# A change to a kernel

A Trainium2 kernel in raw Bass. Each change is traced through the code before it is run; then its result is given, and at the end why.

## The inputs

From the reference program:

~~~python
D_MODEL = 2048
BATCH = 1
SEQ = 512
DEPTH = 1
PLE_DIM = 256
MLA_HEADS = 8
QK_NOPE = 128
QK_ROPE = 64
V_HEAD = 128
Q_LORA = 512
KV_LORA = 256
ROPE_THETA = 10000.0
Q_BLOCK = 128
SGU_GROUPS = 8
SGU_GROUP_DIM = 128
CHUNK = 128
MLA_WIDTH = MLA_HEADS * V_HEAD
SGU_WIDTH = SGU_GROUPS * SGU_GROUP_DIM
MIX_WIDTH = MLA_WIDTH + SGU_WIDTH
OFF_CKV = Q_LORA
OFF_KR = Q_LORA + KV_LORA
OFF_U = OFF_KR + QK_ROPE
OFF_V = OFF_U + SGU_WIDTH
IN_COLS = OFF_V + SGU_WIDTH
PEER_HEADS = 8
PEER_KEYS = 128
PEER_QDIM = 256
PEER_TOPK = 16
N_EXPERTS = PEER_KEYS * PEER_KEYS
EPS = 1e-6
kernel_name = "hymba_mla_sgu_peer_ple_block"
_drawn_inputs = setup_inputs
def setup_inputs(seed: int = 0) -> dict:
    key = jax.random.key(seed)
    ks = iter(jax.random.split(key, 40))
    def nrm(shape, scale):
        return jax.random.normal(next(ks), shape, dtype=jnp.float32) * scale
    def gain(shape):
        return 1.0 + nrm(shape, 0.02)
    L = DEPTH
    x = nrm((BATCH, SEQ, D_MODEL), 1.0)
    p = nrm((DEPTH, BATCH, SEQ, PLE_DIM), 1.0)
    positions = (jax.random.randint(next(ks), (BATCH, 1), 0, 4096, dtype=jnp.int32)
                 + jnp.arange(SEQ, dtype=jnp.int32)[None, :])
    return {
        "x": x,
        "p": p,
        "positions": positions,
        "g_mix": gain((L, D_MODEL)),
        "w_in": nrm((L, D_MODEL, IN_COLS), D_MODEL ** -0.5),
        "g_cq": gain((L, Q_LORA)),
        "w_uq": nrm((L, Q_LORA, MLA_HEADS * (QK_NOPE + QK_ROPE)), Q_LORA ** -0.5),
        "g_ckv": gain((L, KV_LORA)),
        "w_ukv": nrm((L, KV_LORA, MLA_HEADS * (QK_NOPE + V_HEAD)), KV_LORA ** -0.5),
        "g_ln_sgu": gain((L, SGU_GROUPS, SGU_GROUP_DIM)),
        "b_ln_sgu": nrm((L, SGU_GROUPS, SGU_GROUP_DIM), 0.02),
        "w_sgu": nrm((L, SGU_GROUPS, CHUNK, CHUNK), CHUNK ** -0.5),
        "b_sgu": gain((L, SGU_GROUPS, CHUNK)),
        "g_out_attn": gain((L, MLA_WIDTH)),
        "g_out_sgu": gain((L, SGU_WIDTH)),
        "w_out": nrm((L, MIX_WIDTH, D_MODEL), MIX_WIDTH ** -0.5),
        "g_ffn": gain((L, D_MODEL)),
        "w_peer_q": nrm((L, D_MODEL, PEER_HEADS * PEER_QDIM), D_MODEL ** -0.5),
        "peer_k1": nrm((L, PEER_HEADS, PEER_KEYS, PEER_QDIM // 2), (PEER_QDIM // 2) ** -0.5),
        "peer_k2": nrm((L, PEER_HEADS, PEER_KEYS, PEER_QDIM // 2), (PEER_QDIM // 2) ** -0.5),
        "peer_u": nrm((L, N_EXPERTS, D_MODEL), D_MODEL ** -0.5),
        "peer_v": nrm((L, N_EXPERTS, D_MODEL), PEER_HEADS ** -0.5),
        "g_ple": gain((L, D_MODEL)),
        "w_ple_gate": nrm((L, D_MODEL, D_MODEL), D_MODEL ** -0.5),
        "w_ple_proj": nrm((L, PLE_DIM, D_MODEL), PLE_DIM ** -0.5),
        "g_final": gain((D_MODEL,)),
    }
def setup_inputs(seed=0):
    import zlib
    import numpy as np
    out = dict(_drawn_inputs(seed))
    spreads = {}
    factors = {'g_cq': 3.633,
     'g_ckv': 2.765,
     'g_ln_sgu': 23.554,
     'b_ln_sgu': 25.01,
     'b_sgu': 16.718,
     'g_out_attn': 10.805,
     'g_out_sgu': 11.006,
     'g_ffn': 10.756,
     'g_ple': 64.0,
     'g_final': 7.494}
    for name, (base, spread) in spreads.items():
        noise = np.random.default_rng([zlib.crc32(name.encode()), seed]).standard_normal(out[name].shape)
        drawn = base * np.exp(spread * noise) if base else spread * noise
        out[name] = __import__('jax').numpy.asarray(drawn.astype(out[name].dtype))
    for name, factor in factors.items():
        out[name] = (out[name] * factor).astype(out[name].dtype)
    return out
~~~

## The kernel

This version passes the check below. Parts that the changes do not touch are left out, as marked.

~~~python
import math
import concourse.bass as bass
from concourse import mybir
from contextlib import ExitStack, contextmanager
P = 128
T = 512
NT = T // P
D = 2048
KD = D // P
HEADS = 8
ROPE_D = 64
QL, KVL = 512, 256
KQ, KKV = QL // P, KVL // P
SGU_TILES = 8
# ... lines 15 to 27 stand in the diff
BACK = [0, 1, 2, 3]
WIDE = 2048 // GROUP
HEAD_U = 3
ROUTE_U = HEAD_U * HEADS
ADDS_FIRST = 132
FIRST_PICK, LAST_PICK = ROUTE_U + 4, KEYS - GROUP - 2
U_PICKS, LATE = 70, 4
FIRST_SLOT = 2
def u_step(c):
    if c > KEYS - GROUP:
        return 2 * (U_PICKS - LATE) + min(c - KEYS + GROUP, 2 * LATE)
    return (min(max(c, FIRST_PICK), LAST_PICK) - FIRST_PICK) * 2 * (U_PICKS - LATE) // (LAST_PICK - FIRST_PICK)
def v_step(g, q):
    slots = GROUP * (NGROUPS - 1) - FIRST_SLOT
    return 2 * U_PICKS + max(0, GROUP * g + q - FIRST_SLOT) * 2 * (PICKS - U_PICKS) // slots
ROW_AT, ROW_USED, ROW_TURN = [], [], []
for _j in range(PICKS):
    _at = _j % 3 if _j < U_PICKS - LATE else 2 if _j < U_PICKS else 3 + _j % 2
    ROW_USED.append(max([j for j in range(_j) if ROW_AT[j] == _at], default=-1))
    ROW_TURN.append(1 + ROW_AT.count(_at))
    ROW_AT.append(_at)
# ... lines 49 to 92 left out
class Steps:
    def __init__(self, eng, sem):
        self.eng, self.sem, self.base, self.k = eng, sem, 0, 0
    def did(self, ins):
        ins.then_inc(self.sem, 1)
        self.k += 1
    def settle(self):
        self.eng.wait_ge(self.sem, self.base + self.k)
# ... lines 101 to 108 left out
def trunk_layer(nc, a, stream, out, gates_dram, pre_dram):
    F, R, U32, I32 = mybir.dt.float32, mybir.dt.float32r, mybir.dt.uint32, mybir.dt.int32
    ACT = mybir.ActivationFunctionType
    ALU = mybir.AluOpType
    AX = mybir.AxisListType.X
    base = (nc.sbuf_base + 31) // 32 * 32
    KB = 1024
    def at(name, shape, dt, offset):
        return nc.alloc_sbuf_tensor_at(name, [P] + shape, dt, offset=base + offset)
    H0, A0, RING0, W0, M0, C0 = 0, 32 * KB, 96 * KB, 144 * KB, 176 * KB, 192 * KB
    hT = at("hT", [KD, T], F, H0)
# ... lines 120 to 149 left out
    rows = [at(f"rows{i}", [2, D], F, o) for i, o in enumerate((W0, W0 + 16 * KB, W0 + 32 * KB, A0, A0 + 16 * KB))]
    gain_row = at("gain_row", [D], F, W0 + 24 * KB)
    b_rep = at("b_rep", [KD, P], F, W0 + 16 * KB)
    b_early = at("b_early", [KD, T], F, A0)
    b_acc = at("b_acc", [KD, P], F, A0 + 48 * KB)
# ... lines 155 to 184 left out
    tmp = [at(f"tmp{i}", [T], F, C0 + 2 * KB * i) for i in range(2)]
    sq = [at(f"sq{i}", [T], F, C0 + (4 + 2 * i) * KB) for i in range(2)]
    gates_r = at("gates_r", [NT, P], F, C0)
    idx_d = at("idx_d", [NTD, P], U32, C0 + 2 * KB)
    idx_s = at("idx_s", [P], U32, C0 + 2 * KB + 1536)
    pre_in = [at(f"pre_in{i}", [TD], F, C0 + 2 * KB * i) for i in range(2)]
    gate_in = [at(f"gate_in{i}", [TD], F, C0 + 4 * KB + 1536 * i) for i in range(2)]
    ut = [at(f"ut{i}", [TD], F, C0 + 7 * KB + 1536 * i) for i in range(2)]
    ssum = at("ssum", [T], F, C0 + 8 * KB)
    rstd = at("rstd", [T], F, C0 + 10 * KB)
# ... lines 195 to 204 stand in the diff
    pick_w = at("pick_w", [P], F, C0 + 13 * KB + 512)
    ones = at("ones", [P], F, C0 + 14 * KB)
    gains = at("gains", [NGAINS], F, C0 + 14 * KB + 512)
    smax = at("smax", [32], F, C0 + 14 * KB + 864)
    nbias = at("nbias", [32], F, C0 + 14 * KB + 992)
    rsum = at("rsum", [32], F, C0 + 14 * KB + 1120)
    rinv = at("rinv", [32], F, C0 + 14 * KB + 1248)
    idx_e = at("idx_e", [P], U32, C0 + 14 * KB + 864)
    held = at("held", [1], F, C0 + 14 * KB + 1376)
    rtok = at("rtok", [NT], F, C0 + 14 * KB + 1408)
    tok_base = at("tok_base", [NT], F, C0 + 14 * KB + 1440)
    zeros = at("zeros", [256], F, H0 + 31 * KB)
    ctx = ExitStack()
    with ctx:
        ps = ctx.enter_context(nc.psum_tensor("ps", [P, 8, 512], F))
        def sem(name):
            return ctx.enter_context(nc.semaphore(name))
# ... lines 222 to 257 left out
        gates_added = [sem(f"gates_added{i}") for i in range(2)]
        gates_loaded = [sem(f"gates_loaded{i}") for i in range(2)]
        gelu_done, act_gated, act_whi, act_wlo, h_acc, h_seeded = (
            sem("gelu_done"), sem("act_gated"), sem("act_whi"), sem("act_wlo"), sem("h_acc"), sem("h_seeded"))
# ... lines 262 to 270 stand in the diff
        sig_done, h_gated = sem("sig_done"), sem("h_gated")
        row_summed, row_mean, row_root, row_diag, row_spread = (
            sem("row_summed"), sem("row_mean"), sem("row_root"), sem("row_diag"), sem("row_spread"))
        out_ready, out_stored = sem("out_ready"), sem("out_stored")
        block = ctx.enter_context(nc.Block())
        a_tok = ps[:, 0:4, :].rearrange("p b (c d) -> p (b c) d", c=4)
        def rstd_of(name):
            return {"cq": rstdL, "ckv": rstdL, "sgu": rstdB}.get(name, rstd)
# ... lines 279 to 294 left out
        def _(sp):
            def load(n, src, parity):
# ... lines 297 to 301 left out
                sp.dma_start(raw[parity][:, :], src).then_inc(raw_loaded[parity], 16)
            sp.dma_start(raw[0][:, 0:1024], stream["v"][0, :, 0:1024]).then_inc(first_loaded, 16)
            sp.dma_start(gains[:, :], a["gains"]).then_inc(gains_loaded, 16)
            for i in range(8):
                sp.dma_start(hT[:, 2 * i:2 * i + 2, :], a["x"][:, 2 * i:2 * i + 2, :]).then_inc(x_loaded[i], 16)
# ... lines 307 to 338 left out
            for c in range(KEYS - GROUP, KEYS):
                load(nu + c, stream["pu"][c, :, :], c % 2)
                if c == KEYS - GROUP:
                    for b in range(2):
                        sp.wait_ge(gates_added[b], 16 * NTD * TOPK * HEADS // 2)
                    sp.wait_ge(b_loaded, 32 * SETS)
# ... lines 345 to 379 left out
            for half in range(2):
                t = slice(256 * half, 256 * half + 256)
                for i in range(4):
                    sp.wait_ge(out_ready, 16 * half + 4 * i + 4)
                    sp.dma_start(out[:, 4 * i:4 * i + 4, t], hT[:, 4 * i:4 * i + 4, t]).then_inc(out_stored, 16)
            sp.wait_ge(out_stored, 16 * 8)
# ... lines 386 to 391 stand in the diff
                                    base=0, pattern=[[-1, P]], channel_multiplier=1).then_inc(causal_built, 1)
            for dst, src in ((ident[:, :], a["consts"][:, 0:128]), (iota[:, :], a["consts"][:, 128:128 + TOPK])):
                pool.dma_start(dst, src).then_inc(consts_loaded, 16)
            pool.dma_start(tok_base[:, :], a["consts"][:, 386:390]).then_inc(consts_loaded, 16)
            pool.wait_ge(act_lo, 8)
            pool.dma_start(wsT[:, :, :], a["ws"]).then_inc(rows_loaded, 16)
            pool.dma_start(sgu_rows[:, :, :, :].rearrange("p a b c -> p (a b c)"),
                           a["rows"].partition_broadcast(P)).then_inc(rows_loaded, 16)
# ... lines 400 to 409 left out
            fills = -(-KEYS * TD // 2048)
            for i in range(fills):
                if i >= 2:
                    pool.wait_ge(gates_zeroed[i % 2], 16 * (i // 2))
                w = min(2048, KEYS * TD - 2048 * i)
                pool.dma_start(blank[:, 2048 * i:2048 * i + w].rearrange("p (a b) -> p a b", b=256),
                               zeros[:, :].unsqueeze(1).to_broadcast([P, w // 256, 256])).then_inc(gates_zeroed[i % 2], 16)
# ... lines 417 to 424 left out
            for i in (3, 0, 1, 2):
                if i == 0:
                    pool.wait_ge(score_done, HEADS * NT)
                pool.dma_start(hT[:, 4 * i:4 * i + 4, :], a["x"][:, 4 * i:4 * i + 4, :]).then_inc(x_again, 16)
# ... lines 429 to 433 left out
            def add_gates(n):
                h, r = divmod(n, NTD * TOPK)
                t, k = divmod(r, TOPK)
                if r == 0:
                    pool.wait_ge(routed, h + 1)
                    if h >= 1:
                        pool.wait_ge(gates_added[(h - 1) % 2], 16 * NTD * TOPK * ((h + 1) // 2))
                c = h * TOPK + k
                m = min(P, TD - t * P)
                pool.indirect_dma_start(
                    out=gates_flat, out_offset=bass.IndirectOffsetOnAxis(ap=idx_d[0:m, t, c:c + 1], axis=0),
                    in_=gates_r[0:m, t, c:c + 1], in_offset=None, compute_op=ALU.add).then_inc(gates_added[h % 2], 16)
            added = ADDS_FIRST
# ... lines 447 to 463 stand in the diff
                nc.gpsimd.tensor_tensor(pre_in[b][:, :], pre_in[b][:, :], gate_in[b][:, :], ALU.mult).then_inc(act_gated, 1)
            for j in range(U_PICKS - LATE + 1):
                gather(j)
                if j >= 1:
                    for n in range(added, min(added + 4, HEADS * NTD * TOPK)):
                        add_gates(n)
                        added = n + 1
            assert added == HEADS * NTD * TOPK
            for c in range(GROUP):
                apply_gates(c, c % 2)
# ... lines 474 to 486 stand in the diff
            def hi(n, parity, used, late=0):
                if isinstance(n, int):
                    at_n = raw_at(n)
# ... lines 490 to 496 left out
            def square(name, k, src):
# ... lines 498 to 500 left out
                A(sq[k0(k) % 2][:, :], src, ACT.Square).then_inc(sq_ready, 1)
            def root(name):
                act.wait_ge(mean_ready, NORMS[name] + 1)
                dst = rstd_of(name)
                A(dst[:, :], dst[:, :], ACT.Sqrt).then_inc(root_ready, 1)
# ... lines 506 to 508 left out
            def gain_hi(name, k):
                A(aH[:, k, :], hT[:, k, :], ACT.Copy, scale=gain(name, k)).then_inc(act_hi, 1)
# ... lines 511 to 533 left out
            A(causalR[:, :], rstd[:, 0:P], ACT.Copy).then_inc(consts_ready, 1)
# ... lines 535 to 597 left out
            for s in range(2):
                n = S0["ukv"] + s
                hi(n + 1, (n + 1) % 2, CUM[n - 1])
                for m in range(8):
                    act.wait_ge(tile_done, CUM[n - 1] + m + 1)
                    dst = kT[:, m, :] if s == 0 else vA[:, m % 4, 512 * (m // 4):512 * (m // 4) + 512]
                    A(dst, ps[:, 4 + m % 4, :], ACT.Copy).then_inc(kv_copied, 1)
# ... lines 605 to 649 left out
            def mixed_square(i, j):
                act.wait_ge(h_mixed, 2 * i + j + 1)
                act.wait_ge(sq_added, N_SQ["ffn"] - 1 + 2 * i + j)
                A(sq[j][:, :], hT[:, 2 * i + j, :], ACT.Square).then_inc(sq_ready, 1)
# ... lines 654 to 707 left out
            for r in range(4):
                act.wait_ge(b_tok_done, r + 1)
                A(b_early[:, 4 * r:4 * r + 4, TA:T], ps[:, r, :].rearrange("p (a b) -> p a b", a=4), ACT.Copy).then_inc(b_tok_early, 1)
# ... lines 711 to 715 left out
            def weight_hi(c, j, b, src):
                act.wait_ge(act_gated, c + 1)
                A(actH[b][:, j, 0:TD], src[:, :], ACT.Copy).then_inc(act_whi, 1)
            u_beat(ROUTE_U, 0, nu + ROUTE_U, 0)
            gate_exps(HEADS - 1)
            for r in range(4):
                act.wait_ge(tok_done_h, r + 1)
                A(hT[:, 4 * r:4 * r + 4, TA:T], ps[:, r, :].rearrange("p (a b) -> p a b", a=4), ACT.Copy).then_inc(tok_copied, 1)
            u_beat(ROUTE_U + 1, 1, nu + ROUTE_U + 1, 0)
            def weigh_pick(j):
                act.wait_ge(dot_done, j + 1)
                if j < A_PICKS:
                    d, w, g = dots[:, j:j + 1], pick_w[:, j:j + 1], gates_r[:, NTD, j:j + 1]
                else:
                    i = j - A_PICKS
                    d, w, g = dots_b[:, i:i + 1], pick_wb[:, i:i + 1], gates_b[:, i:i + 1]
                A(d, d, ACT.Gelu_apprx_tanh).then_inc(dot_gelu, 1)
                act.wait_ge(dot_gelu, j + 1)
                if j == A_PICKS:
                    act.wait_ge(b_loaded, 32 * SETS)
                A(w, d, ACT.Copy, scale=g).then_inc(pick_weighed, 1)
# ... lines 737 to 745 stand in the diff
                    act.wait_ge(routed, HEADS)
                if 0 <= c - ROUTE_U - 6 < SETS:
                    bring_set(c - ROUTE_U - 6)
# ... lines 749 to 758 left out
            def seed(v):
                k = v % KD
                act.wait_ge(h_acc, v - 3)
                A(ps[:, 4 + k % 4, 0:TD], hT[:, k, 0:TD], ACT.Copy).then_inc(h_seeded, 1)
            def unload(v):
# ... lines 764 to 766 left out
                A(hT[:, k, 0:TD], ps[:, 4 + k % 4, 0:TD], ACT.Copy).then_inc(h_acc, 1)
# ... lines 768 to 772 left out
            def v_beat(g, q, b, m, i, tail=False):
                hi(nv + GROUP * g + q + 1, (q + 1) % 2, CUM[m + q - 1] + 4 * GROUP * i)
                turn(KD * g + 2 * q - 1)
                if isinstance(g, int) and (g, q) == (0, 0):
                    gelu(KEYS - 1, 1)
                    store_chunk(KEYS - 1, 1)
                    act.wait_ge(b_tok_early, 4)
                    A(b_tok[:, :, :], b_early[:, :, TA:T], ACT.Copy).then_inc(b_tok_ready, 1)
# ... lines 781 to 793 left out
            for q in range(GROUP):
                v_beat(g, q, 1, nv + GROUP * g, 0, tail=True)
                if q == 1:
                    for r in range(4):
                        act.wait_ge(back_done, r + 1)
                        A(hT[:, 4 * r:4 * r + 4, TA:T], ps[:, BACK[r], :].rearrange("p (a b) -> p a b", a=4),
                          ACT.Copy).then_inc(back_copied, 1)
                    act.wait_ge(back_copied, 4)
                if q == 5:
# ... lines 803 to 809 stand in the diff
                    gain_hi("ple", k)
            act.wait_ge(h_acc, 16 * g + KD)
            square("ple", KD - 1, hT[:, KD - 1, :])
            gain_hi("ple", KD - 1)
# ... lines 814 to 821 left out
            def gate_tile(i, j):
# ... lines 823 to 829 left out
                A(sq[j][:, :], hT[:, 2 * i + j, :], ACT.Square).then_inc(sq_ready, 1)
# ... lines 831 to 837 left out
            for half in range(2):
                t = slice(256 * half, 256 * half + 256)
                for j in range(2):
# ... lines 841 to 845 left out
                    A(sq[j][:, t], hT[:, 14 + j, t], ACT.Square).then_inc(sq_ready, 1)
                row_root_of(2 + half, slice(2 * half, 2 * half + 2))
        @block.vector
        def _(dve):
# ... lines 850 to 853 left out
            def lo(n, parity):
                dve.wait_ge(hi_ready, n + 1)
                src = raw[raw_at(n) if isinstance(n, int) else parity]
                V.tensor_tensor(wL[parity][:, :], src[:, :], wH[parity][:, :].bitcast(F), ALU.subtract).then_inc(lo_ready, 1)
            def add_square(name, k, first=False, par=None):
# ... lines 859 to 865 left out
                else:
                    dve.wait_ge(sq_added, n)
                    V.tensor_tensor(ssum[:, :], ssum[:, :], s[:, :], ALU.add).then_inc(sq_added, 1)
            def mean_of(name, width, bank):
                dst = rstd_of(name)
                dve.wait_ge(sum_done, NORMS[name] + 1)
                V.tensor_scalar(dst[:, :], ps[:, bank, :], 1.0 / width, EPS, ALU.mult, ALU.add).then_inc(mean_ready, 1)
            def row_mean_of(n, width, bank, t):
                dve.wait_ge(row_summed, n)
                V.tensor_scalar(rtok[:, t], ps[:, bank, t], 1.0 / width, EPS, ALU.mult, ALU.add).then_inc(row_mean, 1)
            def row_inverse(n, t, diag=diag):
# ... lines 877 to 880 left out
                V.tensor_tensor(diag[:, t, :], ident[:, :].unsqueeze(1).to_broadcast([P, count, P]),
                                rtok[:, t].unsqueeze(2).to_broadcast([P, count, P]), ALU.mult).then_inc(row_diag, 1)
            def inverse_root(name, width, bank):
                mean_of(name, width, bank)
                dst = rstd_of(name)
                dve.wait_ge(root_ready, NORMS[name] + 1)
                V.reciprocal(dst[:, :], dst[:, :]).then_inc(rstd_ready, 1)
                dve.wait_ge(rstd_ready, NORMS[name] + 1)
            def gain_lo(name, k):
                dve.wait_ge(act_hi, N_SC[name] + k + 1)
                V.scalar_tensor_tensor(aL[:, k, :], hT[:, k, :], gain(name, k), aH[:, k, :].bitcast(F),
                                       ALU.mult, ALU.subtract).then_inc(act_lo, 1)
# ... lines 893 to 924 left out
            def layer_norm(t):
# ... lines 926 to 943 left out
                V.tensor_tensor(v, v, sgu_rows[:, 2, :, :].rearrange("p a b -> p (a b)"), ALU.add).then_inc(v_ready, 1)
            for j in range(7):
# ... lines 946 to 950 left out
                V.tensor_tensor(cT[:, j, :], ps[:, 6 + j % 2, :], rstd[:, :], ALU.mult).then_inc(c_copied, 1)
                if j < 4:
                    add_square("cq", j, first=j == 0)
            def angle(dst, quarter):
# ... lines 955 to 960 left out
                src = tmp[0]
                for part in two_pi_parts():
                    st.did(V.scalar_tensor_tensor(dst[:, :], tmp[1][:, :], -part, src[:, :], ALU.mult, ALU.add))
                    st.settle()
                    src = dst
                st.did(V.tensor_scalar(dst[:, :], dst[:, :], quarter * 2 * PI, PI_BELOW, ALU.add, ALU.min))
                st.settle()
                V.tensor_scalar(dst[:, :], dst[:, :], -PI_BELOW, None, ALU.max).then_inc(angle_ready, 1)
            def scale_latent(name, k0, count):
                for k in range(count):
                    V.scalar_tensor_tensor(cT[:, k0 + k, :], cT[:, k0 + k, :], gain(name, k), rstdL[:, :],
                                           ALU.mult, ALU.mult).then_inc(c_scaled, 1)
            for m in range(8):
# ... lines 974 to 1000 left out
                V.tensor_tensor(mixT[:, 8 + m, :], ps[:, 4 + m % 2, :], rstd[:, :], ALU.mult).then_inc(u_scaled, 1)
            for s in range(3):
# ... lines 1003 to 1009 left out
                for g in range(4 * s, 4 * s + 4):
# ... lines 1011 to 1021 left out
                    V.tensor_tensor(mixT[:, 8 + g, :], mixT[:, 8 + g, :], tmp[g % 2][:, :], ALU.mult).then_inc(sgu_ready, 1)
# ... lines 1023 to 1025 left out
            def rope(j, src, dst):
# ... lines 1027 to 1030 left out
                V.tensor_tensor(dst, tmp[0][:, :], tmp[1][:, :], ALU.add).then_inc(rope_ready, 1)
# ... lines 1032 to 1054 left out
            def attn_low(h):
                dve.wait_ge(attn_hi, h + 1)
                V.scalar_tensor_tensor(aL[:, h, :], mixT[:, h, :], gain("attn", h), aH[:, h, :].bitcast(F),
                                       ALU.mult, ALU.subtract).then_inc(attn_lo, 1)
            ITEMS = HEADS * NT
            for n in range(ITEMS + 1):
                if n == 8:
                    lo(S0["out"] + 1, 1)
                if n < ITEMS:
# ... lines 1064 to 1067 left out
                    V.tensor_scalar(nbias[:, n:n + 1], smax[:, n:n + 1], -SCALE, None, ALU.mult).then_inc(nbias_ready, 1)
                if n >= 1:
# ... lines 1070 to 1074 left out
                    V.tensor_scalar(prob[m % 2][:, 0:w], prob[m % 2][:, 0:w], rinv[:, m:m + 1], None, ALU.mult).then_inc(p_ready, 1)
# ... lines 1076 to 1079 left out
                if 0 <= n - 9 < SGU_TILES:
                    g = n - 9
                    V.scalar_tensor_tensor(mixT[:, 8 + g, :], mixT[:, 8 + g, :], gain("sgu", g), rstdB[:, :],
                                           ALU.mult, ALU.mult).then_inc(sgu_scaled, 1)
# ... lines 1084 to 1103 left out
            def residual(i, j, split=True):
# ... lines 1105 to 1107 left out
                V.tensor_tensor(tmp[j][:, :], ps[:, 2 + j, :], rstdB[:, :], ALU.mult).then_inc(mix_scaled, 1)
                dve.wait_ge(mix_scaled, 2 * i + j + 1)
                V.tensor_tensor(tmp[j][:, :], tmp[j][:, :], ps[:, j, :], ALU.add).then_inc(mix_summed, 1)
                dve.wait_ge(mix_summed, 2 * i + j + 1)
                V.tensor_tensor(hT[:, 2 * i + j, :], hT[:, 2 * i + j, :], tmp[j][:, :], ALU.add).then_inc(h_mixed, 1)
# ... lines 1113 to 1179 left out
            def pair_indices(h):
# ... lines 1181 to 1186 left out
                V.tensor_tensor(gate_e[:, :, :], best[:, :, :], best[:, :, 0:1].to_broadcast([P, NT, TOPK]),
                                ALU.subtract).then_inc(gate_sub, 1)
                st.settle()
                st.did(V.tensor_single_scalar(best_k[:, 0, :, :], best_at[:, :, :], 4, ALU.logical_shift_right))
                st.did(V.tensor_single_scalar(best_k[:, 1, :, :], best_at[:, :, :], 15, ALU.bitwise_and))
                st.settle()
                st.did(V.tensor_copy(best_kf[:, :, :, :], best_k[:, :, :, :]))
                st.settle()
            def index_of(s):
                m3 = match[:, :, :, :].rearrange("p t a b -> p (t a) b")
                st.did(V.tensor_tensor(m3, iota[:, 0:TOPK].unsqueeze(1).to_broadcast([P, NT * TOPK, TOPK]),
                                       best_kf[:, s, :, :].rearrange("p t k -> p (t k)").unsqueeze(2)
                                       .to_broadcast([P, NT * TOPK, TOPK]), ALU.is_equal))
                st.settle()
                st.did(V.tensor_tensor(match[:, :, :, :], match[:, :, :, :],
                                       top_atf[:, s, :, :].unsqueeze(2).to_broadcast([P, NT, TOPK, TOPK]), ALU.mult))
                st.settle()
                st.did(V.tensor_reduce(one_of[:, s, :, :], match[:, :, :, :], AX, ALU.add))
                st.settle()
            def route_head(h):
                index_of(1)
                expert = one_of[:, 0, :, :]
                st.did(V.scalar_tensor_tensor(expert, expert, float(KEYS), one_of[:, 1, :, :], ALU.mult, ALU.add))
                st.settle()
                st.did(V.tensor_copy(idx_s[:, bass.ts(h, TOPK)], one_of[:, 0, NTD, :]))
                st.did(V.tensor_copy(idx_e[:, bass.ts(h, TOPK)], one_of[:, 0, NTD - 1, :]))
                st.did(V.scalar_tensor_tensor(idx_d[:, :, bass.ts(h, TOPK)], one_of[:, 0, 0:NTD, :], float(TD),
                                              tok_base[:, 0:NTD].unsqueeze(2).to_broadcast([P, NTD, TOPK]), ALU.mult, ALU.add))
                dve.wait_ge(gate_exp, h + 1)
                st.did(V.reduce_sum(gate_sum[:, :], gate_e[:, :, :], AX))
                st.settle()
                st.did(V.reciprocal(gate_inv[:, :], gate_sum[:, :]))
                st.settle()
                V.tensor_tensor(gates_r[:, :, bass.ts(h, TOPK)], gate_e[:, :, :],
                                gate_inv[:, :].unsqueeze(2).to_broadcast([P, NT, TOPK]), ALU.mult).then_inc(routed, 1)
                dve.wait_ge(routed, h + 1)
            def scale_chunk(uc, b, tiles):
                dve.wait_ge(tile_done, tiles)
                if not (isinstance(uc, int) and uc < 2):
# ... lines 1226 to 1239 stand in the diff
                uc = HEAD_U * h
                at_n = lambda j: CUM[m + j] + 2 * HS * i
                if not first:
                    scale_chunk(uc - 1, chunk_at(b, -1), at_n(-1))
# ... lines 1244 to 1288 left out
            dve.wait_ge(tok_copied, 4)
            V.scalar_tensor_tensor(a_tok, hT[:, :, TA:T], rtok[:, NTD:NTD + 1],
                                   gain_row[:, :].rearrange("p (a b) -> p a b", a=KD), ALU.mult, ALU.mult).then_inc(a_tok_ready, 1)
            dve.wait_ge(a_tok_ready, 1)
# ... lines 1293 to 1298 stand in the diff
                else:
                    act_of, d = b_tok[:, :, :], dots_b[:, j - A_PICKS:j - A_PICKS + 1]
                r3 = rows[ROW_AT[j]][:, 0, :].rearrange("p (a b) -> p a b", a=KD)
# ... lines 1302 to 1307 stand in the diff
                if j < A_PICKS:
                    V.scalar_tensor_tensor(hT[:, :, TA:T], v3, pick_w[:, j:j + 1], hT[:, :, TA:T],
                                           ALU.mult, ALU.add).then_inc(pick_done, 1)
                elif j == A_PICKS:
                    V.tensor_scalar(b_acc[:, :, :], v3, pick_wb[:, 0:1], None, ALU.mult).then_inc(pick_done, 1)
                else:
                    V.scalar_tensor_tensor(b_acc[:, :, :], v3, pick_wb[:, j - A_PICKS:j - A_PICKS + 1], b_acc[:, :, :],
                                           ALU.mult, ALU.add).then_inc(pick_done, 1)
# ... lines 1316 to 1320 left out
            def weight_lo(c, j, b, src):
                dve.wait_ge(act_whi, c + 1)
                V.tensor_tensor(actL[b][:, j, 0:TD], src[:, :], actH[b][:, j, 0:TD].bitcast(F), ALU.subtract).then_inc(act_wlo, 1)
            def accumulate(k, tiles):
                dve.wait_ge(tile_done, tiles)
                h = hT[:, k, 0:TD]
                V.tensor_tensor(h, h, ps[:, 4 + k % 4, 0:TD], ALU.add).then_inc(h_acc, 1)
# ... lines 1328 to 1369 left out
            for q in range(GROUP):
# ... lines 1371 to 1375 left out
                    dve.wait_ge(p_hi, 1)
                    V.tensor_tensor(pL[:, :, :], pRaw[:, :, :], pH[:, :, :].bitcast(F), ALU.subtract).then_inc(p_lo, 1)
                if q == 0:
                    dve.wait_ge(h_acc, 16 * g)
# ... lines 1380 to 1388 stand in the diff
            accumulate(15, CUM[nv + GROUP * NGROUPS - 1])
            square_split(14)
            square_split(15)
            lo(S0["proj"] + 1, 1)
# ... lines 1393 to 1395 left out
            def gated(i, j, first=False):
# ... lines 1397 to 1403 left out
                V.tensor_tensor(tmp[j][:, :], ps[:, j, :], rstd[:, :], ALU.mult).then_inc(g_scaled, 1)
                dve.wait_ge(sig_done, m + 1)
                st.did(V.tensor_tensor(tmp[j][:, :], tmp[j][:, :], projT[:, m, :], ALU.mult))
                st.settle()
                V.tensor_tensor(hT[:, m, :], hT[:, m, :], tmp[j][:, :], ALU.add).then_inc(h_gated, 1)
# ... lines 1409 to 1416 left out
            def half_scaled(half, j):
# ... lines 1418 to 1420 left out
                V.tensor_tensor(tmp[j][:, t], ps[:, 2 * half + j, t], rstd[:, t], ALU.mult).then_inc(g_scaled, 1)
            def half_gated(half, j):
# ... lines 1423 to 1425 left out
                st.did(V.tensor_tensor(tmp[j][:, t], tmp[j][:, t], projT[:, 14 + j, t], ALU.mult))
                st.settle()
                V.tensor_tensor(hT[:, 14 + j, t], hT[:, 14 + j, t], tmp[j][:, t], ALU.add).then_inc(h_gated, 1)
            def half_square(half, j):
# ... lines 1430 to 1433 left out
                V.tensor_tensor(ssum[:, t], ssum[:, t], sq[j][:, t], ALU.add).then_inc(sq_added, 1)
            def final(half, tiles):
# ... lines 1436 to 1438 left out
                for k in tiles:
                    V.scalar_tensor_tensor(hT[:, k, t], hT[:, k, t], gain("final", k), ps[:, 7 - half, t],
                                           ALU.mult, ALU.mult).then_inc(out_ready, 1)
# ... lines 1442 to 1462 left out
        def _(pe):
            mm = nc.tensor.matmul
# ... lines 1465 to 1468 left out
            def norm_sum(name, bank):
                pe.wait_ge(sq_added, N_SQ[name] + {"cq": 4, "ckv": 2, "sgu": 8, "attn": 8}.get(name, 16))
                mm(ps[:, bank, :], ones[:, :], ssum[:, :], start=True, stop=True).then_inc(sum_done, 1)
# ... lines 1472 to 1550 left out
            def swap(j, src):
                mm(ps[:, 2 + j % 2, :], perm[:, :], src, start=True, stop=True).then_inc(swap_done, 1)
# ... lines 1553 to 1607 left out
            for n in range(ITEMS + 3):
                if n < ITEMS:
# ... lines 1610 to 1621 left out
                    mm(ps[:, n % 3, t], identR[:, :], causalR[:, :], start=False, stop=True).then_inc(score_done, 1)
# ... lines 1623 to 1694 left out
            def head_slots(h, b, first=False, last=False):
# ... lines 1696 to 1707 left out
                for s in range(1, HEAD_U):
                    if last and s == HEAD_U - 1:
                        pe.wait_ge(rep_ready, 1)
                        pe.wait_ge(pq_copied, 2 * HEADS)
                        pe.wait_ge(tops_done, HEADS - 1)
                        for k in range(KD):
                            ins = nc.tensor.transpose(ps[:, k // 4, (k % 4) * P:(k % 4 + 1) * P], b_rep[:, k, :], ident[:, :])
                            if k % 4 == 3:
                                ins.then_inc(b_tok_done, 1)
# ... lines 1717 to 1725 left out
            for k in range(KD):
                if k % 4 == 0:
                    pe.wait_ge(b_tok_early, k // 4 + 1)
                ins = nc.tensor.transpose(ps[:, k // 4, (k % 4) * P:(k % 4 + 1) * P], hT[:, k, TA:T], ident[:, :])
# ... lines 1730 to 1735 left out
            def v_slot(n, parity, g, q, b, first=False):
                seeded = 0 < g < NGROUPS - 1
                pe.wait_ge(lo_ready, n + 1)
                for m in range(2):
# ... lines 1740 to 1749 left out
                    for c in range(GROUP):
# ... lines 1751 to 1753 left out
                        ins = three(ps[:, 4 + k % 4, 0:TD], wH[parity][:, w], wL[parity][:, w], actH[b][:, c, 0:TD], actL[b][:, c, 0:TD],
# ... lines 1755 to 1764 left out
            for q in range(GROUP):
                v_slot(nv + GROUP * (NGROUPS - 1) + q, q % 2, NGROUPS - 1, q, 1)
                if q == 0:
                    pe.wait_ge(pick_done, PICKS)
                    for k in range(KD):
                        ins = nc.tensor.transpose(ps[:, BACK[k // 4], (k % 4) * P:(k % 4 + 1) * P], hT[:, k, TA:T], ident[:, :])
# ... lines 1771 to 1780 stand in the diff
                n = S0["proj"] + s
                pe.wait_ge(lo_ready, n + 1)
                for m in range(8):
# ... lines 1784 to 1791 left out
                if s == 0:
                    pe.wait_ge(back_copied, 4)
# ... lines 1794 to 1819 left out
def kernel(**inputs):
# ... lines 1821 to 1836 left out
    arrays = {
# ... lines 1838 to 1840 left out
        "gains": np.concatenate([cols(v[k].reshape(-1)) for k in ("g_mix", "g_ffn", "g_ple", "g_final", "g_out_attn", "g_out_sgu", "g_cq", "g_ckv")], axis=1),
        "rows": np.concatenate([v[k].reshape(1, 1024) for k in ("b_sgu", "g_ln_sgu", "b_ln_sgu")], axis=1),
        "ws": v["w_sgu"][0].transpose(2, 0, 1),
        "keys": np.stack([v["peer_k1"][0], v["peer_k2"][0]], axis=1).transpose(3, 0, 1, 2),
        "s_v": w_in[:, off_v:].reshape(4, 4, P, 2, 512).transpose(3, 0, 2, 1, 4).reshape(8, P, 2048),
        "s_u": tiles(w_in[:, off_u:off_v]),
        "s_c": tiles(np.concatenate([w_in[:, :off_kr], kr, kr], axis=1)),
        "s_uq": wide(np.concatenate([uq[:, :, :128].reshape(QL, -1), uq[:, :, 128:].reshape(QL, -1)], axis=1), 512),
        "s_ukv": wide(np.concatenate([ukv[:, :, :128].reshape(KVL, -1), ukv[:, :, 128:].reshape(KVL, -1)], axis=1), 1024),
        "s_out": tiles(v["w_out"][0]),
        "s_pq": tiles(v["w_peer_q"][0]),
# ... lines 1852 to 1857 stand in the diff
    }
    half = ROPE_D // 2
    consts = np.zeros((P, 390), np.float32)
    consts[:, 0:128] = np.eye(P, dtype=np.float32)
# ... lines 1862 to 1875 left out
    gates = nc.dram_tensor("gates", (KEYS * KEYS, TD), mybir.dt.float32, kind="Internal").ap()
    out = nc.dram_tensor("out", (P, KD, T), mybir.dt.float32, kind="ExternalOutput").ap()
    pre = nc.dram_tensor("pre", (KEYS, P, TD), mybir.dt.float32, kind="Internal").ap()
# ... lines 1879 to 1881 left out
~~~

## The check

Each version is built for the chip and then run in the instruction-level simulator with its race detector on. The run must end, and the outputs must be finite and agree with the reference within bounds. A version can fail by a data race, a semaphore race, a deadlock, NaN or inf, wrong values, a read of memory that it has not written, or a refusal by the build. The simulator fills memory that was never written with NaN and refuses most reads of bytes that still belong to an earlier tile.

## Change 1, to the kernel above

~~~diff
--- before.py
+++ after.py
@@ -15,13 +15,14 @@
 TOPK = 16
 KEYS = 128
 EPS = 1e-6
-BT = 32
+BT = 42
 TA = T - P
 TD = TA - BT
 NTD = NT - 1
 SETS = P // BT
 A_PICKS = HEADS * TOPK
-B_PICKS = A_PICKS // SETS
+B_PICKS = -(-A_PICKS // SETS)
+SPAN = SETS * BT
 PICKS = A_PICKS + B_PICKS
 GROUP = 8
 NGROUPS = KEYS // GROUP
@@ -195,10 +196,11 @@
     ident = at("ident", [P], F, C0 + 12 * KB)
     iota = at("iota", [TOPK], F, C0 + 12 * KB + 512)
     idx_b = at("idx_b", [B_PICKS], U32, C0 + 12 * KB + 576)
-    gates_b = at("gates_b", [B_PICKS], F, C0 + 14 * KB + 1472)
-    dots_b = at("dots_b", [B_PICKS], F, C0 + 12 * KB + 704)
-    pick_wb = at("pick_wb", [B_PICKS], F, C0 + 14 * KB + 1600)
-    sel = at("sel", [BT], F, C0 + 14 * KB + 1728)
+    idx_b_clear = at("idx_b_clear", [B_PICKS], F, C0 + 12 * KB + 576)
+    gates_b = at("gates_b", [B_PICKS], F, C0 + 12 * KB + 768)
+    dots_b = at("dots_b", [B_PICKS], F, C0 + 14 * KB + 1472)
+    pick_wb = at("pick_wb", [B_PICKS], F, C0 + 14 * KB + 1664)
+    sel = at("sel", [BT], F, C0 + 14 * KB + 864)
     identR = at("identR", [P], R, C0 + 13 * KB)
     causalR = at("causalR", [P], R, C0 + 13 * KB + 512)
     dots = at("dots", [P], F, C0 + 13 * KB)
@@ -262,9 +264,10 @@
         gain_row_loaded, tok_done_h, tok_copied, a_tok_ready = (
             sem("gain_row_loaded"), sem("tok_done_h"), sem("tok_copied"), sem("a_tok_ready"))
         row_landed = [sem(f"row_landed{i}") for i in range(5)]
+        v_row_landed = [sem(f"v_row_landed{i}") for i in range(2)]
         dot_done, dot_gelu, pick_weighed, pick_done = sem("dot_done"), sem("dot_gelu"), sem("pick_weighed"), sem("pick_done")
-        b_loaded, rep_ready, b_tok_done, b_tok_early, b_tok_ready = (
-            sem("b_loaded"), sem("rep_ready"), sem("b_tok_done"), sem("b_tok_early"), sem("b_tok_ready"))
+        b_cleared, b_loaded, rep_ready, b_tok_done, b_tok_early, b_tok_ready = (
+            sem("b_cleared"), sem("b_loaded"), sem("rep_ready"), sem("b_tok_done"), sem("b_tok_early"), sem("b_tok_ready"))
         sel_ready, b_sum_done, b_added = sem("sel_ready"), sem("b_sum_done"), sem("b_added")
         back_done, back_copied = sem("back_done"), sem("back_copied")
         p_loaded, p_hi, p_lo, proj_copied = sem("p_loaded"), sem("p_hi"), sem("p_lo"), sem("proj_copied")
@@ -386,6 +389,8 @@
         @block.gpsimd
         def _(pool):
             nc.gpsimd.memset(ones[:, :], 1.0).then_inc(ones_ready, 1)
+            nc.gpsimd.memset(idx_b_clear[:, :], 0.0).then_inc(b_cleared, 1)
+            nc.gpsimd.memset(gates_b[:, :], 0.0).then_inc(b_cleared, 1)
             nc.gpsimd.memset(rstd[:, 0:P], 0.0).then_inc(pool_step, 1)
             pool.wait_ge(pool_step, 1)
             nc.gpsimd.affine_select(out=rstd[:, 0:P], in_=rstd[:, 0:P], compare_op=ALU.is_ge, fill=-1e30,
@@ -447,17 +452,30 @@
             for n in range(added):
                 add_gates(n)
             pool.wait_ge(a_tok_ready, 1)
+            def ids_of(j):
+                return idx_s[:, j:j + 1] if j < A_PICKS else idx_b[:, j - A_PICKS:j - A_PICKS + 1]
             def gather(j):
+                if ROW_USED[j] >= 0:
+                    pool.wait_ge(pick_done, ROW_USED[j] + 1)
+                pool.indirect_dma_start(
+                    out=rows[ROW_AT[j]][:, :, :].rearrange("p a d -> p (a d)"), out_offset=None, in_=a["uv_rows"],
+                    in_offset=bass.IndirectOffsetOnAxis(ap=ids_of(j), axis=0)).then_inc(row_landed[ROW_AT[j]], 16)
+            def gather_u(j):
                 if j == U_PICKS:
                     pool.wait_ge(b_tok_ready, 1)
                 if j == A_PICKS:
                     pool.wait_ge(b_loaded, 32 * SETS)
                 if ROW_USED[j] >= 0:
+                    pool.wait_ge(dot_done, ROW_USED[j] + 1)
+                pool.indirect_dma_start(
+                    out=rows[ROW_AT[j]][:, 0, :], out_offset=None, in_=a["u_rows"],
+                    in_offset=bass.IndirectOffsetOnAxis(ap=ids_of(j), axis=0)).then_inc(row_landed[ROW_AT[j]], 16)
+            def gather_v(j):
+                if ROW_USED[j] >= 0:
                     pool.wait_ge(pick_done, ROW_USED[j] + 1)
-                ids = idx_s[:, j:j + 1] if j < A_PICKS else idx_b[:, j - A_PICKS:j - A_PICKS + 1]
                 pool.indirect_dma_start(
-                    out=rows[ROW_AT[j]][:, :, :].rearrange("p a d -> p (a d)"), out_offset=None, in_=a["uv_rows"],
-                    in_offset=bass.IndirectOffsetOnAxis(ap=ids, axis=0)).then_inc(row_landed[ROW_AT[j]], 16)
+                    out=rows[ROW_AT[j]][:, 1, :], out_offset=None, in_=a["v_rows"],
+                    in_offset=bass.IndirectOffsetOnAxis(ap=ids_of(j), axis=0)).then_inc(v_row_landed[ROW_AT[j] - 3], 16)
             def apply_gates(c, b):
                 pool.wait_ge(pre_loaded[b], (c - b) * 8 + 16)
                 pool.wait_ge(gates_loaded[b], (c - b) * 8 + 16)
@@ -474,13 +492,17 @@
                 if c % 2 == 0 and U_PICKS - LATE + 1 + c // 2 < U_PICKS:
                     gather(U_PICKS - LATE + 1 + c // 2)
             for j in range(U_PICKS, U_PICKS + 2):
-                gather(j)
+                gather_u(j)
+                gather_v(j)
             for g in range(NGROUPS - 1):
                 for q in range(GROUP):
                     apply_gates(GROUP * (g + 1) + q, q % 2)
                     for o in range(v_step(g, q), v_step(g, q + 1)):
-                        if o % 2 == 1 and o // 2 + 2 < PICKS:
-                            gather(o // 2 + 2)
+                        if o // 2 + 2 < PICKS:
+                            if o % 2 == 0:
+                                gather_u(o // 2 + 2)
+                            else:
+                                gather_v(o // 2 + 2)
         @block.scalar
         def _(act):
             A = nc.scalar.activation
@@ -737,9 +759,12 @@
             at_b = TD - (NTD - 1) * P
             def bring_set(i):
                 dst = slice(i * BT, (i + 1) * BT)
-                src = slice(i * B_PICKS, (i + 1) * B_PICKS)
-                act.dma_start(idx_b[dst, :], idx_e[at_b:P, src]).then_inc(b_loaded, 16)
-                act.dma_start(gates_b[dst, :], gates_r[at_b:P, NTD - 1, src]).then_inc(b_loaded, 16)
+                src = slice(i * B_PICKS, min((i + 1) * B_PICKS, A_PICKS))
+                n = src.stop - src.start
+                if i == 0:
+                    act.wait_ge(b_cleared, 2)
+                act.dma_start(idx_b[dst, 0:n], idx_e[at_b:P, src]).then_inc(b_loaded, 16)
+                act.dma_start(gates_b[dst, 0:n], gates_r[at_b:P, NTD - 1, src]).then_inc(b_loaded, 16)
             for c in range(ROUTE_U + 2, KEYS - GROUP):
                 u_beat(c, c % 2, nu + c, 0)
                 if c == ROUTE_U + 6:
@@ -803,7 +828,7 @@
                     act.wait_ge(p_loaded, 16)
                     A(pH[:, :, :], pRaw[:, :, :], ACT.Copy).then_inc(p_hi, 1)
                 if q == 2:
-                    act.wait_ge(b_added, 1)
+                    act.wait_ge(b_added, 2)
                 for k in ((), (), (0, 1, 2, 3, 4))[q] if q < 3 else (2 * q - 1, 2 * q):
                     act.wait_ge(h_acc, 16 * g + k + 1)
                     square("ple", k, hT[:, k, :])
@@ -1226,14 +1251,14 @@
                     dve.wait_ge(pre_stored[b], (uc - b) * 8)
                 V.tensor_tensor(ut[b][:, :], ps[:, 6 + b, 0:TD], rstd[:, 0:TD], ALU.mult).then_inc(chunk_scaled, 1)
             def spread_tokens():
-                r4 = b_rep[:, :, :].rearrange("p k (r t) -> p k r t", t=BT)
+                r4 = b_rep[:, :, 0:SPAN].rearrange("p k (r t) -> p k r t", t=BT)
+                if SPAN < P:
+                    st.did(V.tensor_scalar(b_rep[:, :, SPAN:P], hT[:, :, TD:TD + P - SPAN], 0.0, None, ALU.mult))
                 st.did(V.tensor_tensor(r4, hT[:, :, TD:TA].unsqueeze(2).to_broadcast([P, KD, SETS, BT]),
                                        gains[:, GAINS["ffn"]:GAINS["ffn"] + KD].unsqueeze(2).unsqueeze(3)
                                        .to_broadcast([P, KD, SETS, BT]), ALU.mult))
-                V.tensor_reduce(sel[:, :], ident[:, :].rearrange("p (r t) -> p t r", t=BT), AX, ALU.add).then_inc(sel_ready, 1)
-                st.settle()
-                r3 = b_rep[:, :, :].rearrange("p k (r t) -> p (k r) t", t=BT)
-                V.tensor_tensor(r3, r3, rstd[:, TD:TA].unsqueeze(1).to_broadcast([P, KD * SETS, BT]), ALU.mult).then_inc(rep_ready, 1)
+                st.settle()
+                V.tensor_tensor(r4, r4, rstd[:, TD:TA].unsqueeze(1).unsqueeze(2).to_broadcast([P, KD, SETS, BT]), ALU.mult).then_inc(rep_ready, 1)
             HS = 2 + HEAD_U
             def retrieve(h, b, i, m, first=False):
                 n = S0["head"] + HS * h
@@ -1293,6 +1318,8 @@
             def dot(j):
                 dve.wait_ge(row_landed[ROW_AT[j]], 16 * ROW_TURN[j])
                 if j == A_PICKS:
+                    dve.wait_ge(b_loaded, 32 * SETS)
+                    V.tensor_reduce(sel[:, :], ident[:, 0:SPAN].rearrange("p (r t) -> p t r", t=BT), AX, ALU.add).then_inc(sel_ready, 1)
                     dve.wait_ge(b_tok_ready, 1)
                 if j < A_PICKS:
                     act_of, d = a_tok, dots[:, j:j + 1]
@@ -1302,6 +1329,8 @@
                 V.scalar_tensor_tensor(r3, r3, 1.0, act_of, ALU.mult, ALU.mult, accum_out=d).then_inc(dot_done, 1)
             def add_row(j):
                 dve.wait_ge(pick_weighed, j + 1)
+                if j >= U_PICKS:
+                    dve.wait_ge(v_row_landed[ROW_AT[j] - 3], 16 * ROW_TURN[j])
                 if j >= 1:
                     dve.wait_ge(pick_done, j)
                 v3 = rows[ROW_AT[j]][:, 1, :].rearrange("p (a b) -> p a b", a=KD)
@@ -1380,9 +1409,11 @@
                 elif q >= 2:
                     if q == 2:
                         dve.wait_ge(b_sum_done, 1)
-                        V.tensor_tensor(hT[:, :, TD:TA], hT[:, :, TD:TA],
-                                        ps[:, BACK[0], 0:KD * BT].rearrange("p (k t) -> p k t", t=BT), ALU.add).then_inc(b_added, 1)
-                        dve.wait_ge(b_added, 1)
+                        for r in range(2):
+                            ks = slice(8 * r, 8 * r + 8)
+                            V.tensor_tensor(hT[:, ks, TD:TA], hT[:, ks, TD:TA],
+                                            ps[:, BACK[r], 0:8 * BT].rearrange("p (k t) -> p k t", t=BT), ALU.add).then_inc(b_added, 1)
+                        dve.wait_ge(b_added, 2)
                     for k in range(0 if q == 2 else 2 * q - 2, 2 * q):
                         square_split(k)
                 accumulate(2 * q, CUM[m - 1] + 1)
@@ -1771,10 +1802,10 @@
                         if k % 4 == 3:
                             ins.then_inc(back_done, 1)
                 if q == 1:
-                    pe.wait_ge(back_copied, 1)
+                    pe.wait_ge(back_copied, 2)
                     pe.wait_ge(sel_ready, 1)
                     for k in range(KD):
-                        ins = mm(ps[:, BACK[0], k * BT:(k + 1) * BT], b_acc[:, k, :], sel[:, :], start=True, stop=True)
+                        ins = mm(ps[:, BACK[k // 8], k % 8 * BT:(k % 8 + 1) * BT], b_acc[:, k, :], sel[:, :], start=True, stop=True)
                     ins.then_inc(b_sum_done, 1)
             pe.wait_ge(p_lo, 1)
             for s in range(2):
@@ -1852,6 +1883,8 @@
         "s_pu": v["peer_u"][0].reshape(KEYS, KEYS, KD, P).transpose(1, 3, 2, 0).reshape(KEYS, P, 2048),
         "s_pv": v["peer_v"][0].reshape(KEYS, NGROUPS, GROUP, GROUP, WIDE).transpose(1, 3, 0, 2, 4).reshape(KEYS, P, 2048),
         "uv_rows": np.concatenate([v["peer_u"][0], v["peer_v"][0]], axis=1),
+        "u_rows": v["peer_u"][0],
+        "v_rows": v["peer_v"][0],
         "ffn_row": v["g_ffn"].reshape(1, D),
         "s_proj": wide(v["w_ple_proj"][0], 1024),
         "s_gate": tiles(v["w_ple_gate"][0]),
~~~

### Trace

**Step 1. The diff, in order.**
- Constants: BT 32→42, so TD=384-42=342, SETS=128//42=3, B_PICKS=ceil(128/3)=43, SPAN=126, PICKS=171.
- SBUF: `idx_b`, its float alias `idx_b_clear`, `gates_b`, `dots_b`, `pick_wb` and `sel` get new sizes or offsets.
- Semaphores: two `v_row_landed` and one `b_cleared` are new.
- Pool start: two memsets.
- Pool gathers: `gather` keeps the uv form; `gather_u` and `gather_v` handle j>=70, with new calls in the last loop.
- ACT: `bring_set` takes 43, 43 and 42 columns; the `b_added` wait goes from 1 to 2.
- DVE: `spread_tokens` pads columns 126 and 127; `sel` is built in `dot(128)`; `add_row` waits on V rows; the final add is split over two banks.
- PE: selection matmuls go to BACK[0] and BACK[1].
- Host: arrays `u_rows` and `v_rows`.

**Step 2. SBUF bytes.**
- `idx_b` is 43*4=172 bytes, 12K+576 to 748. It starts where `iota` ends (512+64).
- `gates_b` runs 768 to 940, below `identR` at 13K.
- `dots_b` runs 14K+1472 to 1644, and `tok_base` ends at 1456. `pick_wb` runs 1664 to 1836, inside the about 1,880 left.
- `sel` runs 864 to 1032 over `smax`, `nbias` and `idx_e`; step 7 takes it up.
- Bytes 832 to 940 of the 12K block are new ground for these buffers. Lines 155 to 184 are left out, so another owner there cannot be excluded. The printed allocations show none.

**Step 3. Does TD=342 break other shapes?**
- Blank fill: 128*342=43776, 22 fills, the last w=43776-43008=768=3*256. The old width gave 45056/2048=22, so the `gates_zeroed` counts stay.
- Flat indices reach about 16384*342=5.6M, below 2^24, so fp32 arithmetic keeps them exact.
- `add_gates` at t=2 takes m=342-256=86 rows, and `at_b`=86 gives 42 rows to the sets. The two meet exactly.
- Matmul width 342 fits one bank. `pre_in` uses 1368 bytes, below 1536, so `gates_r[:, NTD]` survives.

**Step 4. Clearing and `bring_set`.** Set 0 fills partitions 0..41 with picks 0..42, set 1 fills 42..83 with 43..85, and set 2 fills 84..125 with 86..127, 42 columns. Column 42 of set 2 and all of partitions 126 and 127 keep the memset value. Could the memset land after the copies? `act.wait_ge(b_cleared, 2)` comes before the first copy, and only the two memsets increment it. Pool reads `idx_b` by DMA after `b_loaded` reaches 96, six copies of 16, each behind ACT's wait. The memset is therefore ordered before that read. Float 0.0 has zero bits, hence expert 0, a valid row. Weights there are finite times 0. SP also waits for 96 before `pre_in` overwrites `gates_r`.

**Step 5. `spread_tokens`.** The pad writes `b_rep[:, :, 126:128]` from `hT[:, :, 342:344]` times 0.0, finite zeros. The product writes 0:126, so the two outputs are disjoint. `st.settle()` covers both before the in-place multiply by `rstd`, whose completion is `rep_ready`. The transposes wait on that, so the pad has landed too. The multiply needs three free dims because k and r no longer merge; the first product already carries a three-dim broadcast, and the Trainium skill describes this instruction form as three 3-D patterns (the page on DVE scalar operands). Partitions 126 and 127 of `b_tok` become zero, giving finite dots.

**Step 6. The split gathers.** For j>=70 the slot is 3+j%2. Picks 70 and 71 have ROW_USED=-1 and turn 1. `gather_u(70)` waits `b_tok_ready` before overwriting `b_early`, and `gather_v(70)` follows on the same issuing queue.
- First reuse: o=140 issues `gather_u(72)` after `dot_done`>=71. `dot(70)` has then finished its in-place write of half 0. `gather_v(72)` waits `pick_done`>=71, so half 1 is free.
- Middle: `gather_u(128)` waits `b_loaded` 96, and `ids_of(128)` is column 0 of `idx_b`.
- Last: `gather_u(170)` at o=336 and `gather_v(170)` at 337; later o values fail the `< PICKS` test.

Can two DMAs in flight share one count? `gather_u(72)` is issued after `dot(70)`, which waited for 16 on `row_landed[3]`. `gather_v(72)` is issued after `add_row(70)`, which waited for `v_row_landed[0]`. Each semaphore has one transfer in flight, as the DMA page of the Trainium skill requires. Turns 1 and 2 give 16 and 32 for both families. For j<70 `gather` still brings both halves and `add_row` skips the V wait.

A cycle? `v_step` ends at 140+118*202//118=342=2*171, with at most two steps per slot. Pool blocks at step o on DVE's work for pick o//2, whose rows were requested four steps earlier. Its own slot's `apply_gates` precedes the wait. The V row needed by `add_row(o//2)` was likewise requested earlier, so no wait points forward in the printed lines. The DVE and ACT turn lines are left out.

**Step 7. `sel` over `idx_e`.** `dot(128)` waits `b_loaded` 96 and only then reduces, so the three DMA reads of `idx_e` are complete. Routing and attention users of those bytes are long past. The reduce view is [P,42,3] over `ident[:, 0:126]`; partitions 126 and 127 sum to zero. `ident` is never printed as overwritten. PE waits `sel_ready` in the tail, well after pick 128, so moving the increment causes no stall cycle.

**Step 8. PSUM of the selection.** k=0..7 writes bank 0, columns 0..335; k=8..15 writes bank 1. The old single-bank form would need 672 columns. PE waits `back_copied` 2, so ACT has copied out banks 0 and 1; its reads of 2 and 3 may continue in other banks. Every matmul has start=True on disjoint columns and nothing accumulates. DVE waits `b_sum_done`, incremented by the last matmul, and PE completes matmuls in order. The adds take [P,8,42] on both sides, and both increments are waited for as 2 by DVE and ACT. Does a projection matmul overwrite bank 1 too soon? The last v slots need `h_acc` from accumulates that DVE issues after the `b_added` wait; the exact PE wait lines are left out, but `accumulate(2 * q, ...)` stands after it.

**Step 9. Remaining places.** `u_rows` and `v_rows` are [16384,2048], matching [P,2048] destinations. Three semaphores are added; the total cannot be formed. The selection operands `b_acc` and `sel` are both fp32. Pick 128 starts `b_acc` with an overwrite, and the final sum gathers all 128 picks of each of the 42 tokens once.

**Step 10. Weighing.** No fault was found in the printed lines. The riskiest access is the separate U overwrite of a row whose V half is still needed; it writes only half 0 and is closed by `pool.wait_ge(dot_done, ROW_USED[j] + 1)`. The remaining doubt is the early memset of bytes up to 12K+940 against unseen allocations, and unseen users of the changed counts. The forecast is a pass.

Verdict before the run: it passes the check (chance of passing: 80 in 100).

### Result

The version read memory that it had not written, or went out of bounds.

~~~text
RuntimeError: Attempt to read data for sbuf tensor idx_b_144 (id: 101) accessed memory that's potentially conflicting with
  - idx_b_clear_145 (line 118, 
~~~

## Trying a fix

The message refuses a read through `idx_b_144` (id 101) because bytes under it belong to `idx_b_clear_145`. Its "line 118", where the print is cut, is the return inside `at` after the change's extra line above it, so it names an allocation. The added line `idx_b_clear = at(...)` puts a second tensor on the same 172 bytes, and Pool's memset writes through it. `bring_set` then writes `idx_b` only on partitions 0 to 125, and column 42 of set 2 not at all. The remaining bytes still belong to the alias when `gather_u(128)` likely reads a full column. The order through `b_cleared` is sound; ownership is not. The zeros must be written through `idx_b` itself, so the alias goes. `gates_b` is already cleared under its own name.

~~~diff
--- before.py
+++ after.py
@@ -197,5 +197,4 @@
     iota = at("iota", [TOPK], F, C0 + 12 * KB + 512)
     idx_b = at("idx_b", [B_PICKS], U32, C0 + 12 * KB + 576)
-    idx_b_clear = at("idx_b_clear", [B_PICKS], F, C0 + 12 * KB + 576)
     gates_b = at("gates_b", [B_PICKS], F, C0 + 12 * KB + 768)
     dots_b = at("dots_b", [B_PICKS], F, C0 + 14 * KB + 1472)
@@ -390,5 +389,5 @@
         def _(pool):
             nc.gpsimd.memset(ones[:, :], 1.0).then_inc(ones_ready, 1)
-            nc.gpsimd.memset(idx_b_clear[:, :], 0.0).then_inc(b_cleared, 1)
+            nc.gpsimd.memset(idx_b[:, :], 0).then_inc(b_cleared, 1)
             nc.gpsimd.memset(gates_b[:, :], 0.0).then_inc(b_cleared, 1)
             nc.gpsimd.memset(rstd[:, 0:P], 0.0).then_inc(pool_step, 1)
~~~

Both the clear and the six copies now write under the names that are later read, so column reads find one owner and expert 0 in the spare places. Counts, offsets and waits stay as they were. The memset now writes an unsigned dtype, where zero has the same bits. The remaining risk is an unseen user of bytes 12K+576 to 940 between the clear and the copies, or a later fault in the selection sum. Chance of passing: 77 in 100.

The patched version passed the check.

The run confirms that `idx_b` is now accepted and that nothing behind it fails; the patched version was not run on a chip. The patch only quiets the check: the memset puts the same zero word at the same address at the same point of Pool's order, behind the same `b_cleared` count. It gives up the second name and nothing else of the change. The printed lines show no other place to mend.

## Why change 1 failed

The stated check refuses most reads of bytes that still belong to an earlier tile, and it goes by the allocation through which the bytes were last written, not by their value. Before the change, BT=32 gave four sets of 32 partitions and 32 columns, so the copies wrote every cell of `idx_b` under its own name. By the code only the checker objects: the zero word is expert 0, and `b_cleared` and `b_loaded` order the memset before the read.

The trace in hindsight. Step 4 went wrong. It found the exact cells, "Column 42 of set 2 and all of partitions 126 and 127 keep the memset value", and closed them with "Float 0.0 has zero bits, hence expert 0, a valid row". It tested order and bit value, and assumed that a write through one name serves a read through another at the same address.

Step 1 had listed `idx_b_clear` as the float alias of `idx_b`, but step 2 summed only the bytes of `idx_b` and did not name the alias. Setting the three lines `memset(idx_b_clear[:, :], 0.0)`, `act.dma_start(idx_b[dst, 0:n], ...)` and the whole-column `ids_of(j)` side by side, with the check's refusal rule, shows the failure before any run.

The recounted numbers hold: 342, 3 sets, 126, 171 picks, 22 fills, 96 on `b_loaded`, and `o` of 336 and 337 for the last pick. Step 10 ranked the U overwrite as riskiest and left out this read. Its doubt about the early memset over unseen allocations did not show in the run of the patched version, which clears the same bytes.

To carry over. When a change writes a buffer through a second allocation over the same bytes, subtract the cells later written under the reading name from the cells read; a remainder that still belongs to the other name is refused by this check in most reads, even when its bits and order are right.
